# A change to a kernel

A Trainium2 kernel in raw Bass. Each change is traced through the code before it is run; then its result is given, and at the end why.

## The inputs

From the reference program:

~~~python
D_MODEL = 2048
BATCH = 1
SEQ = 256
DEPTH = 1
D_MIX = D_MODEL
D_CONF = D_MIX // 2
D_SC = D_MIX - D_CONF
CONF_KERNEL = 31
SC_KERNEL = 3
D_IN_PROJ = 2 * D_CONF + 3 * D_SC
PEER_HEADS = 8
N_KEYS = 128
N_EXPERTS = N_KEYS * N_KEYS
D_KEY = 256
D_HALF = D_KEY // 2
TOPK_HALF = 16
TOPK = 16
TOKEN_BLOCK = 128
LN_EPS = 1e-5
DEEPNORM_ALPHA = (2.0 * DEPTH) ** 0.25
DEEPNORM_BETA = (8.0 * DEPTH) ** -0.25
kernel_name = 'hybrid_conformer_shortconv_peer_layer'
_drawn_inputs = setup_inputs
def setup_inputs(seed: int = 0) -> dict:
    key = jax.random.key(seed)
    ks = jax.random.split(key, 20)
    f32 = jnp.float32
    L = DEPTH
    def nrm(k, shape, scale):
        return jax.random.normal(k, shape, f32) * scale
    return {
        'x': jax.random.normal(ks[0], (BATCH, SEQ, D_MODEL), f32),
        'w_in': nrm(ks[1], (L, D_MODEL, D_IN_PROJ), D_MODEL ** -0.5),
        'b_in': nrm(ks[2], (L, D_IN_PROJ), 0.02),
        'conf_conv_w': nrm(ks[3], (L, CONF_KERNEL, D_CONF), CONF_KERNEL ** -0.5),
        'conf_conv_b': nrm(ks[4], (L, D_CONF), 0.02),
        'conf_ln_g': 1.0 + nrm(ks[5], (L, D_CONF), 0.02),
        'conf_ln_b': nrm(ks[6], (L, D_CONF), 0.02),
        'sc_conv_w': nrm(ks[7], (L, SC_KERNEL, D_SC), SC_KERNEL ** -0.5),
        'sc_conv_b': nrm(ks[8], (L, D_SC), 0.02),
        'w_out': nrm(ks[9], (L, D_MIX, D_MODEL), D_MIX ** -0.5 * DEEPNORM_BETA),
        'b_out': nrm(ks[10], (L, D_MODEL), 0.02),
        'ln1_g': 1.0 + nrm(ks[11], (L, D_MODEL), 0.02),
        'ln1_b': nrm(ks[12], (L, D_MODEL), 0.02),
        'w_q': nrm(ks[13], (L, D_MODEL, PEER_HEADS * D_KEY), D_MODEL ** -0.5),
        'sub_keys': nrm(ks[14], (L, PEER_HEADS, 2, N_KEYS, D_HALF), D_HALF ** -0.5),
        'peer_u': nrm(ks[15], (L, N_EXPERTS, D_MODEL), D_MODEL ** -0.5),
        'peer_v': nrm(ks[16], (L, N_EXPERTS, D_MODEL), DEEPNORM_BETA),
        'ln2_g': 1.0 + nrm(ks[17], (L, D_MODEL), 0.02),
        'ln2_b': nrm(ks[18], (L, D_MODEL), 0.02),
    }
def setup_inputs(seed=0):
    import zlib
    import numpy as np
    out = dict(_drawn_inputs(seed))
    spreads = {}
    factors = {'conf_ln_g': 2.901, 'conf_ln_b': 3.508, 'sc_conv_b': 2.734, 'ln2_g': 2.826, 'ln2_b': 2.842}
    for name, (base, spread) in spreads.items():
        noise = np.random.default_rng([zlib.crc32(name.encode()), seed]).standard_normal(out[name].shape)
        drawn = base * np.exp(spread * noise) if base else spread * noise
        out[name] = __import__('jax').numpy.asarray(drawn.astype(out[name].dtype))
    for name, factor in factors.items():
        out[name] = (out[name] * factor).astype(out[name].dtype)
    return out
~~~

## The kernel

This version passes the check below. Parts that the changes do not touch are left out, as marked.

~~~python
import concourse.bass as bass
from concourse import mybir
from contextlib import ExitStack
P = 128
T = 256
TB = T // P
D = 2048
KT = D // P
HALF = KT // 2
CONF_TILES = 8
SC_TILES = 8
TAPS = 31
SC_TAPS = 3
HEADS = 8
TOPK = 16
N_KEYS = 128
DCH = 512
NCH = D // DCH
GROUP = 4
GROUPS = N_KEYS // GROUP
QUARTER = 32
GROUPS_Q = QUARTER // GROUP
BATCH = 8
PARTS = 3
ALPHA = 2.0 ** 0.25
EPS = 1e-5
RAW = 4
SPLIT = 4
LEAD = 3
HLEAD = LEAD + 1
AHEAD = 6
UP_FIRST = 8
UP_LOOPS = 8
U_CONF = 0
U_SC = U_CONF + 2 * 2 * CONF_TILES
U_OUT = U_SC + 3 * 2 * SC_TILES
U_Q = U_OUT + NCH * HALF
U_PRE = U_Q + 2 * 2 * HEADS
U_MAIN = U_PRE + AHEAD * GROUP * 2
STEP = 4
GSTEP = GROUP * STEP
U_TAIL = U_MAIN + (GROUPS - AHEAD) * GSTEP
U_END = U_TAIL + AHEAD * 2 * GROUP
X1_ORDER = [(0, 0), (0, 1), (0, 2), (1, 0), (1, 1), (0, 3), (1, 2), (1, 3)]
X1_HALF = 5
LN2_VECTOR = [(0, 0), (0, 1), (1, 0), (1, 1), (1, 2)]
LN2_POOL = [(0, 3), (0, 2), (1, 3)]
PC_B = 0
PC_CW = PC_B + 2 * CONF_TILES + 3 * SC_TILES
PC_CB = PC_CW + CONF_TILES * TAPS
PC_LG = PC_CB + CONF_TILES
PC_LB = PC_LG + CONF_TILES
PC_SW = PC_LB + CONF_TILES
PC_SB = PC_SW + SC_TILES * SC_TAPS
PC_END = PC_SB + SC_TILES
def build(nc, x_t, x_nat, w_in, w_out, w_q, u_w, v_w, params, sub_keys, b_out, ln1_g, ln1_b, ln2_g, ln2_b, out):
# ... lines 57 to 60 left out
    ALU = mybir.AluOpType
    ACT = mybir.ActivationFunctionType
    AX = mybir.AxisListType
    ds = bass.ds
    ctx = ExitStack()
    with ctx:
        def sb(name, shape, dt, where=ctx):
            return where.enter_context(nc.sbuf_tensor(name, shape, dt))
        def sem(name):
            return ctx.enter_context(nc.semaphore(name))
# ... lines 71 to 75 left out
        acc = sb("acc", [P, TB, D], f32)
        iota = sb("iota", [P, P], f32)
        iota_t = sb("iota_t", [P, P, BATCH], bf16)
        ident = sb("ident", [P, P], f32)
        stats = sb("stats", [P, TB, NCH, 6], f32)
        mv = sb("mv", [P, TB, 2], f32)
        rstd = sb("rstd", [P, TB, 1], f32)
        early = ExitStack()
        keys = sb("keys", [P, 2 * HEADS * N_KEYS], f32, early)
        xt_raw = sb("xt_raw", [P, KT, T], f32, early)
        prm = sb("prm", [P, PC_END], f32, early)
        apad = sb("apad", [P, CONF_TILES, TAPS - 1 + T], f32, early)
        cacc = sb("cacc", [P, 2, CONF_TILES, T], f32, early)
        mix_hi = sb("mix_hi", [P, KT, T], f32r, early)
# ... lines 90 to 104 left out
        tab2 = sb("tab2", [P, T], bf16)
        gate_t = sb("gate_t", [P, PARTS, T], bf16)
        gate_r = sb("gate_r", [P, T], f32)
# ... lines 108 to 127 left out
        sel = sb("sel", [P, 3, TB, HEADS, TOPK], f32, route)
# ... lines 129 to 133 left out
        bank = [ctx.enter_context(nc.psum_tensor(f"bank{i}", [P, DCH], f32)) for i in range(8)]
        y_banks = [[bank[6], bank[7]], [bank[4], bank[5]], [bank[1], bank[3]], [bank[0], bank[2]]]
        def x1_bank(b, d):
            return bank[d if b else NCH + d]
# ... lines 138 to 183 left out
        sel_done = sem("sel_done")
        sel_tr = sem("sel_tr")
        tabs_copied = sem("tabs_copied")
        tabs_done = sem("tabs_done")
# ... lines 188 to 194 left out
        cf_done = sem("cf_done")
        chi_done = sem("chi_done")
        clo_done = sem("clo_done")
        acc_done = sem("acc_done")
        ln2_in = sem("ln2_in")
        ln2_rstd = sem("ln2_rstd")
        pool_ln = sem("pool_ln")
        fin = sem("fin")
        fin_pool = sem("fin_pool")
        y0_done = sem("y0_done")
        v0_done = sem("v0_done")
        out_done = sem("out_done")
        block = ctx.enter_context(nc.Block())
        PER_HEAD = 2 * 11 + 2 + 12
        def batches(g, j):
            if isinstance(g, int) and g == 0:
                for r in range(2):
                    n = 2 * j + r
                    yield n + T // BATCH, QUARTER, QUARTER, BATCH * n, n % 2
            else:
                q = (g + 1) // GROUPS_Q + 1
                n = GROUP * ((g + 1) % GROUPS_Q) + j
                yield GROUP * (g + 1) + j + T // BATCH, QUARTER * q, QUARTER * (q % 2), BATCH * n, j % 2
        def wait_lo(engine, u, slot_u):
            slot = slot_u % SPLIT
            engine.wait_ge(lo_done[slot], u - slot + SPLIT)
        def vector_takes(u):
            if U_Q <= u < U_PRE + 2 * UP_FIRST:
                return u % SPLIT == 0 and u != U_Q
            return u % 2 == 0
        @block.sync
        def _(sp):
            def load(slot, src, u=None):
                if u is not None:
                    wait_lo(sp, u - RAW, slot)
                sp.dma_start(raw[:, slot, :], src).then_inc(raw_in[slot], 16)
            def load_x(c):
                sp.dma_start(xt_raw[:, 4 * c:4 * c + 4, :], x_t[:, 4 * c:4 * c + 4, :]).then_inc(xt_in[c], 16)
            load(0, w_in[0])
            load_x(0)
            load_x(1)
            load(1, w_in[1])
            load_x(2)
            load_x(3)
            load(2, w_in[2])
            load(3, w_in[3])
            def stream(src, base, first, end):
                with sp.Fori(first // RAW, end // RAW) as i:
                    for s in range(RAW):
                        load(s, src[RAW * i + s], base + RAW * i + s)
            stream(w_in, 0, RAW, 4 * RAW)
            sp.dma_start(acc[:, :, :], x_nat.rearrange("(b p) d -> p b d", p=P)).then_inc(xn_in, 16)
            stream(w_in, 0, 4 * RAW, 7 * RAW)
            sp.dma_start(bo[:, :], b_out.to_broadcast([P, D])).then_inc(bo_in, 16)
            stream(w_in, 0, 7 * RAW, 10 * RAW)
            sp.dma_start(keys[:, :], sub_keys).then_inc(keys_in, 16)
            stream(w_in, 0, 10 * RAW, U_OUT)
            stream(w_out, U_OUT, 0, U_Q - U_OUT)
            for dst, src in ((ln_g, ln1_g), (ln_b, ln1_b)):
                sp.dma_start(dst, src.to_broadcast([P, D])).then_inc(ln1_in, 16)
            stream(w_q, U_Q, 0, U_PRE - U_Q)
            stream(u_w, U_PRE, 0, U_MAIN - U_PRE)
            with sp.Fori(0, (U_TAIL - U_MAIN) // STEP) as i:
                for s in range(STEP):
                    load(s, v_w[2 * i + s] if s < 2 else u_w[2 * AHEAD * GROUP + 2 * i + s - 2],
                         U_MAIN + STEP * i + s)
            with sp.Fori(0, (U_END - U_TAIL) // RAW) as i:
                for s in range(RAW):
                    load(s, v_w[2 * GROUP * (GROUPS - AHEAD) + RAW * i + s], U_TAIL + RAW * i + s)
            sp.wait_ge(cf_done, 24 * GROUP)
            for dst, src in ((ln2g, ln2_g), (ln2b, ln2_b)):
                sp.dma_start(dst, src.to_broadcast([P, D])).then_inc(ln2_in, 16)
            for n, (b, d) in enumerate(LN2_VECTOR):
                sp.wait_ge(fin, n + 1)
                sp.dma_start(out[b * P:(b + 1) * P, d * DCH:(d + 1) * DCH],
                             acc[:, b, d * DCH:(d + 1) * DCH]).then_inc(out_done, 16)
            sp.wait_ge(out_done, 16 * NCH * TB)
        @block.gpsimd
        def _(pool):
            nc.gpsimd.iota(iota[:, :], [[1, P]], base=0, channel_multiplier=0,
                           allow_small_or_imprecise_dtypes=True).then_inc(iota_done, 1)
            pool.wait_ge(iota_done, 1)
            nc.gpsimd.tensor_copy(iota_t[:, :, :], iota[:, :].unsqueeze(2).to_broadcast([P, P, BATCH]))\
                .then_inc(iota_done, 1)
            nc.gpsimd.memset(ident[:, :], 0.0).then_inc(pool_done, 1)
            nc.gpsimd.memset(ones[:, :], 1.0 / (CONF_TILES * P)).then_inc(pool_done, 1)
            nc.gpsimd.memset(apad[:, :, 0:TAPS - 1], 0.0).then_inc(pool_done, 1)
            nc.gpsimd.memset(scpad[:, 0:SC_TAPS - 1], 0.0).then_inc(pool_done, 1)
            pool.wait_ge(pool_done, 4)
            nc.gpsimd.affine_select(out=ident[:, :], in_=ident[:, :], compare_op=ALU.not_equal, fill=1.0,
                                    base=0, pattern=[[-1, P]], channel_multiplier=1).then_inc(pool_done, 1)
            def stream_rest(first, end):
                assert first % RAW == 0 and end % RAW == 0
                with pool.Fori(first // RAW, end // RAW) as i:
                    for s in range(RAW):
                        if not vector_takes(end - RAW + s):
                            pool.wait_ge(hi_done, RAW * i + s + 1)
                            nc.gpsimd.tensor_tensor(w_lo[s][:, :], raw[:, s, :], w_hi[s][:, :].bitcast(f32),
                                                    ALU.subtract).then_inc(lo_done[s], SPLIT)
            stream_rest(0, U_Q)
            pool.wait_ge(hi_done, U_Q + 1)
            nc.gpsimd.tensor_tensor(w_lo[0][:, :], raw[:, 0, :], w_hi[0][:, :].bitcast(f32),
                                    ALU.subtract).then_inc(lo_done[0], SPLIT)
            stream_rest(U_Q, U_PRE + 2 * UP_FIRST)
            stream_rest(U_PRE + 2 * UP_FIRST, U_END)
            pool.wait_ge(ln2_in, 32)
            for n, (b, d) in enumerate(LN2_POOL):
                pool.wait_ge(ln2_rstd, b + 1)
                sl = slice(d * DCH, (d + 1) * DCH)
                nc.gpsimd.tensor_scalar(acc[:, b, sl], acc[:, b, sl], mv[:, b, 0:1], rstd[:, b, :],
                                        ALU.subtract, ALU.mult).then_inc(pool_ln, 1)
                pool.wait_ge(pool_ln, 2 * n + 1)
                nc.gpsimd.tensor_tensor(acc[:, b, sl], acc[:, b, sl], ln2g[:, sl], ALU.mult).then_inc(pool_ln, 1)
                pool.wait_ge(pool_ln, 2 * n + 2)
                nc.gpsimd.tensor_tensor(acc[:, b, sl], acc[:, b, sl], ln2b[:, sl], ALU.add).then_inc(fin_pool, 1)
        @block.scalar
        def _(act):
            act.dma_start(prm[:, :], params).then_inc(prm_in, 16)
            def hi(u, slot_u):
                act.wait_ge(raw_in[slot_u % RAW], 16 // RAW * (u - slot_u % RAW) + 16)
                if not isinstance(u, int) or u >= SPLIT:
                    act.wait_ge(used, USED0 + u - (SPLIT - 1))
                nc.scalar.activation(w_hi[slot_u % SPLIT][:, :], raw[:, slot_u % RAW, :], ACT.Copy).then_inc(hi_done, 1)
            def x_hi(c):
                act.wait_ge(xt_in[c], 16)
                nc.scalar.activation(xt_hi[:, 4 * c:4 * c + 4, :], xt_raw[:, 4 * c:4 * c + 4, :],
                                     ACT.Copy).then_inc(xhi_done, 1)
            hi(0, 0)
            x_hi(0)
# ... lines 324 to 330 left out
            with act.Fori(0, CONF_TILES // 2) as i:
                for b in range(2):
# ... lines 333 to 338 left out
                    nc.scalar.activation(sig[:, b, :], bank[2 + b][:, 0:T], ACT.Sigmoid,
                                         bias=prm[:, ds(PC_B + 2 * t + 1, 1)]).then_inc(sig_done, 1)
                    hi(u + HLEAD + 3, U_CONF + 4 * b + HLEAD + 3)
            for s in range(2):
                hi(U_SC + HLEAD + s, U_SC + HLEAD + s)
            with act.Fori(0, SC_TILES // 4) as i:
                for b in range(4):
# ... lines 346 to 351 left out
                    nc.scalar.activation(hval[:, b % 2, :], bank[2 + b % 2][:, 0:T], ACT.Identity,
                                         bias=prm[:, ds(PC_B + 2 * CONF_TILES + 3 * t + 1, 1)]).then_inc(h_done, 1)
                    for s in range(5, 8):
                        hi(u + HLEAD + s, U_SC + 6 * b + HLEAD + s)
                    act.wait_ge(sc_step, 5 * t + 5)
                    nc.scalar.activation(mix_hi[:, ds(CONF_TILES + t, 1), :].rearrange("p a t -> p (a t)"), smix[:, :],
                                         ACT.Copy).then_inc(s_hi_done, 1)
            def stream_hi(first, n):
                for u in range(first, first + n):
                    hi(u, u)
# ... lines 362 to 370 left out
            for h in range(2):
                for t in range(4 * h, 4 * h + 4):
                    nc.scalar.activation(cacc[:, 1, t, :], cacc[:, 0, t, :], ACT.Silu,
                                         bias=prm[:, PC_LB + t:PC_LB + t + 1],
                                         scale=prm[:, PC_LG + t:PC_LG + t + 1]).then_inc(silu_done, 1)
                act.wait_ge(silu_done, 4 * h + 4)
                nc.scalar.activation(mix_hi[:, 4 * h:4 * h + 4, :], cacc[:, 1, 4 * h:4 * h + 4, :],
                                     ACT.Copy).then_inc(a_hi_done, 1)
                stream_hi(o + 13 + h, 1)
            stream_hi(o + 15, 13)
            act.wait_ge(ln_var, 1)
            nc.scalar.activation(rstd[:, 0, :], mv[:, 0, 1:2], ACT.Sqrt).then_inc(ln_std, 1)
            stream_hi(o + 28, 4)
            act.wait_ge(ln_var, 2)
            nc.scalar.activation(rstd[:, 1, :], mv[:, 1, 1:2], ACT.Sqrt).then_inc(ln_std, 1)
            for n, (b, d) in enumerate(X1_ORDER):
                act.wait_ge(x1_tr, n + 1)
# ... lines 388 to 390 left out
            with act.Fori(0, HEADS // 2) as i:
                for b in range(4):
# ... lines 393 to 396 left out
                    act.wait_ge(s_ready, SC0 + t)
                    nc.scalar.activation(q_t[b % 2][:, :], bank[b % 2][:, 0:T], ACT.Copy).then_inc(qt_done, 1)
                    hi(u + HLEAD + 1, U_Q + 2 * b + HLEAD + 1)
            def gelu(c, bank_no, u_next, again=True):
                act.wait_ge(used, USED0 + u_next)
                if again:
                    act.wait_ge(clo_done, c - AHEAD * GROUP + 1)
                nc.scalar.activation(stash[:, ds(c % (AHEAD * GROUP), 1), :].rearrange("p a t -> p (a t)"),
                                     bank[bank_no][:, 0:T], ACT.Gelu).then_inc(gelu_done, 1)
            def gates_out(m, slot, t0, b):
                act.wait_ge(g_done, m + 1)
                nc.scalar.activation(gates[:, ds(slot, QUARTER), ds(t0, BATCH)].rearrange("p e t -> p t e"),
                                     bank[2 + b][:, :].rearrange("p (t w e) -> p t w e", w=2, e=QUARTER)[:, :, 0, :],
                                     ACT.Copy).then_inc(gates_up, 1)
            def coef_hi(c, r, j):
                act.wait_ge(cf_done, c + 1)
                nc.scalar.activation(c_hi[r][:, j, :],
                                     stash[:, ds(c % (AHEAD * GROUP), 1), :].rearrange("p a t -> p (a t)"),
                                     ACT.Copy).then_inc(chi_done, 1)
            for c in range(UP_FIRST):
                stream_hi(U_PRE + 2 * c + HLEAD, 2)
                if c == 3:
                    act.wait_ge(rt_exp_in, 1)
                    nc.scalar.activation(sel[:, 2], sel[:, 2], ACT.Exp).then_inc(rt_exp, 1)
                gelu(c, c % 2, U_PRE + 2 * c + 2, False)
            act.wait_ge(sel_tr, 1)
            nc.scalar.activation(gate_t[:, 0, :], bank[5][:, 0:T], ACT.Copy).then_inc(tabs_copied, 1)
            with act.Fori(0, UP_LOOPS) as i:
                u = U_PRE + 2 * UP_FIRST + 4 * i + HLEAD
                ur = U_PRE + 2 * UP_FIRST + HLEAD
                for n in range(4):
                    m = 4 * i + n
                    gates_out(m, 0, BATCH * m, n % 2)
                    hi(u + n, ur + n)
                    if n % 2:
                        gelu(UP_FIRST + 2 * i + n // 2, n // 2, u - HLEAD + n + 1, False)
            for c in range(GROUP):
                coef_hi(c, 0, c)
            def group(g, par, ups, builds):
                for j in range(GROUP):
                    if ups:
                        u, ur = U_MAIN + GSTEP * g + STEP * j, U_MAIN + STEP * j
                    else:
                        u, ur = U_TAIL + 2 * GROUP * (g - GROUPS + AHEAD) + 2 * j, U_TAIL + 2 * j
                    if not (isinstance(g, int) and g == GROUPS - 1):
                        coef_hi(GROUP * (g + 1) + j, (par + 1) % 2, j)
                    n = STEP if ups else 2
                    for s in range(n):
                        if s == n - 1 and builds:
                            for m, _, slot, t0, r in batches(g, j):
                                gates_out(m, slot, t0, r)
                        if not (isinstance(u, int) and u + HLEAD + s >= U_END):
                            hi(u + HLEAD + s, ur + HLEAD + s)
                    if ups:
                        gelu(GROUP * (g + AHEAD) + j, j % 2, u + STEP)
# ... lines 452 to 456 left out
                group(g, g % 2, True, False)
            with act.Fori((GROUPS - AHEAD) // 2, GROUPS // 2 - 1) as p:
                for b in range(2):
                    group(2 * p + b, b, False, False)
            for g in range(GROUPS - 2, GROUPS):
                group(g, g % 2, False, False)
            for b in range(TB):
                act.wait_ge(ln_var, TB + b + 1)
                nc.scalar.activation(rstd[:, b, :], mv[:, b, 1:2], ACT.Sqrt).then_inc(ln_std, 1)
            for n, (b, d) in enumerate(LN2_POOL):
                act.wait_ge(fin_pool, n + 1)
                act.dma_start(out[b * P:(b + 1) * P, d * DCH:(d + 1) * DCH],
                              acc[:, b, d * DCH:(d + 1) * DCH]).then_inc(out_done, 16)
        @block.vector
        def _(dve):
            tt = nc.vector.tensor_tensor
            ts = nc.vector.tensor_scalar
            stt = nc.vector.scalar_tensor_tensor
            def lo(u, slot_u):
                if vector_takes(slot_u):
                    dve.wait_ge(hi_done, u + 1)
                    tt(w_lo[slot_u % SPLIT][:, :], raw[:, slot_u % RAW, :], w_hi[slot_u % SPLIT][:, :].bitcast(f32),
                       ALU.subtract).then_inc(lo_done[slot_u % SPLIT], SPLIT)
            def stream_lo(first, n):
                for u in range(first, first + n):
                    lo(u, u)
# ... lines 483 to 485 left out
            def x_lo(c):
                dve.wait_ge(xhi_done, c + 1)
                tt(xt_lo[:, 4 * c:4 * c + 4, :], xt_raw[:, 4 * c:4 * c + 4, :],
                   xt_hi[:, 4 * c:4 * c + 4, :].bitcast(f32), ALU.subtract).then_inc(xlo_done, 1)
            lo(0, 0)
            for c in range(4):
# ... lines 492 to 495 left out
            def tap(t, k, first_wait):
                a = apad[:, ds(t, 1), k:k + T]
                w = prm[:, ds(PC_CW + TAPS * t + k, 1)]
                s = cacc[:, k % 2, ds(t, 1), :]
                dve.wait_ge(taps_done, TAPS0 + first_wait)
                if k == 0:
                    i = ts(s, a, w, prm[:, ds(PC_CB + t, 1)], ALU.mult, ALU.add)
                elif k == 1:
                    i = ts(s, a, w, None, ALU.mult)
                else:
                    i = stt(s, a, w, s, ALU.mult, ALU.add)
                i.then_inc(taps_done, 1)
            chain = [0]
            def link(ins):
                chain[0] += 1
                ins.then_inc(ln_chain, 1)
                return chain[0]
            def chunk(b, d):
                return acc[:, b, d * DCH:(d + 1) * DCH]
            def add_chunk(b, d, psum):
                return link(tt(chunk(b, d), psum[:, :], chunk(b, d), ALU.add))
            def chunk_stats(b, d, added):
                dve.wait_ge(ln_chain, added)
                return link(nc.vector.bn_stats(stats[:, b, d, :], chunk(b, d)))
            def moments(b):
                dve.wait_ge(ln_chain, chain[0])
                dve.wait_ge(ln_chain, link(nc.vector.bn_aggr(mv[:, b, :],
                                                             stats[:, b, :, :].rearrange("p c s -> p (c s)"))))
                nc.vector.tensor_scalar_add(mv[:, b, 1:2], mv[:, b, 1:2], EPS).then_inc(ln_var, 1)
            def inverse(b, count):
                dve.wait_ge(ln_std, count)
                return link(nc.vector.reciprocal(rstd[:, b, :], rstd[:, b, :]))
            def centre(b, d, g):
                return link(stt(chunk(b, d), chunk(b, d), mv[:, b, 0:1], g[:, d * DCH:(d + 1) * DCH],
                                ALU.subtract, ALU.mult))
            def scale(b, d, b_, needs, done):
                dve.wait_ge(ln_chain, needs)
                stt(chunk(b, d), chunk(b, d), rstd[:, b, :], b_[:, d * DCH:(d + 1) * DCH],
                    ALU.mult, ALU.add).then_inc(done, 1)
            def x1_lo(n):
                b, d = X1_ORDER[n]
                dve.wait_ge(x1hi_done, n + 1)
                tt(xt_lo[:, 4 * d:4 * d + 4, b * P:(b + 1) * P], x1_bank(b, d)[:, :].rearrange("p (k t) -> p k t", t=P),
                   xt_hi[:, 4 * d:4 * d + 4, b * P:(b + 1) * P].bitcast(f32), ALU.subtract).then_inc(x1lo_done, 1)
# ... lines 540 to 560 left out
            LO_AT = (1, 4, 7, 10, 13, H2 - 1)
            MIX_AT = 9
# ... lines 563 to 660 left out
            NEG = -3.0e38
# ... lines 662 to 715 left out
            R = [PER_HEAD * (HEADS + 1)]
            def link_rt(ins):
                R[0] += 1
                ins.then_inc(rt, 1)
            lo_units = [u for u in range(U_PRE + 5, U_PRE + 2 * UP_FIRST + LEAD) if vector_takes(u)]
            def lo_next_unit():
                u = lo_units.pop(0)
                lo(u, u)
            dve.wait_ge(rt, R[0])
            tt(sel[:, 2], tv[:, :, :, :], tv[:, :, :, 0:1].to_broadcast([P, TB, HEADS, TOPK]),
               ALU.subtract).then_inc(rt_exp_in, 1)
            link_rt(nc.vector.tensor_single_scalar(tab_u[:, 0], tci[:, :, :, :], 4, ALU.logical_shift_right))
            link_rt(nc.vector.tensor_single_scalar(tab_u[:, 1], tci[:, :, :, :], 15, ALU.bitwise_and))
# ... lines 729 to 733 left out
            def matches(n):
                half, b = decodes[n]
                link_rt(tt(eq[n % 2][:, :, :, :], tab_f[:, half, b].unsqueeze(2).to_broadcast([P, HEADS, TOPK, TOPK]),
                        iota16[:, :, :].unsqueeze(1).to_broadcast([P, HEADS, TOPK, TOPK]), ALU.is_equal))
# ... lines 738 to 762 left out
            tt(sel[:, 2], sel[:, 2], ssum[:, :, :].unsqueeze(3).to_broadcast([P, TB, HEADS, TOPK]),
               ALU.mult).then_inc(sel_done, 1)
            while lo_units:
                lo_next_unit()
            dve.wait_ge(sel_tr, 1)
            nc.vector.tensor_copy(tab1[:, :], bank[4][:, 0:T]).then_inc(tabs_done, 1)
            nc.vector.tensor_copy(tab2[:, :], bank[4][:, T:2 * T]).then_inc(tabs_done, 1)
            dve.wait_ge(tabs_copied, 1)
            tt(gate_r[:, :], bank[5][:, 0:T], gate_t[:, 0, :], ALU.subtract).then_inc(tabs_done, 1)
            dve.wait_ge(tabs_done, 3)
            nc.vector.tensor_copy(gate_t[:, 1, :], gate_r[:, :]).then_inc(tabs_done, 1)
            dve.wait_ge(tabs_done, 4)
            tt(gate_t[:, 2, :], gate_r[:, :], gate_t[:, 1, :], ALU.subtract).then_inc(tabs_done, 1)
            dve.wait_ge(tabs_done, 5)
            def onehot2(m, key0, t0):
                if not (isinstance(m, int) and m == 0):
                    dve.wait_ge(oh_chain, m)
                tt(oh2[:, :, :], iota_t[:, ds(key0, QUARTER), :],
                   tab2[:, ds(t0, BATCH)].unsqueeze(1).to_broadcast([P, QUARTER, BATCH]), ALU.is_equal)\
                    .then_inc(oh_first, 1)
            def onehot1(m, t0, b):
                if not (isinstance(m, int) and m < 2):
                    dve.wait_ge(g_done, m - 1)
                tt(oh1[b][:, :, :], iota_t[:, :, :],
                   tab1[:, ds(t0, BATCH)].unsqueeze(1).to_broadcast([P, P, BATCH]), ALU.is_equal).then_inc(oh_done, 1)
            def gated(m, t0, b):
                dve.wait_ge(oh_first, m + 1)
                tt(oh2g[b][:, :, :, :], oh2[:, :, :].unsqueeze(1).to_broadcast([P, PARTS, QUARTER, BATCH]),
                   gate_t[:, :, ds(t0, BATCH)].unsqueeze(2).to_broadcast([P, PARTS, QUARTER, BATCH]),
                   ALU.mult).then_inc(oh_chain, 1)
            def build(m, key0, t0, b):
                onehot2(m, key0, t0)
                onehot1(m, t0, b)
                gated(m, t0, b)
            def gates_add(m, slot, t0, b):
                dve.wait_ge(gates_up, m + 1)
                sl = gates[:, ds(slot, QUARTER), ds(t0, BATCH)].rearrange("p e t -> p t e")
                tt(sl, bank[2 + b][:, :].rearrange("p (t w e) -> p t w e", w=2, e=QUARTER)[:, :, 1, :], sl,
                   ALU.add).then_inc(gates_done, 1)
            build(0, 0, 0, 0)
            build(1, 0, BATCH, 1)
            def up_pair(i):
                u = U_PRE + 2 * UP_FIRST + 4 * i + LEAD
                ur = U_PRE + 2 * UP_FIRST + LEAD
                for n in range(4):
                    m = 4 * i + n
                    gates_add(m, 0, BATCH * m, n % 2)
                    if not isinstance(m, int) or m + 2 < T // BATCH:
                        build(m + 2, 0, BATCH * (m + 2), n % 2)
                    lo(u + n, ur + n)
            with dve.Fori(0, UP_LOOPS - 1) as i:
                up_pair(i)
            up_pair(UP_LOOPS - 1)
            def stashed(c):
                return stash[:, ds(c % (AHEAD * GROUP), 1), :].rearrange("p a t -> p (a t)")
            def coef(c, slot, gates_needed):
                dve.wait_ge(gelu_done, c + 1)
                dve.wait_ge(gates_done, GATES0 + gates_needed)
                tt(stashed(c), stashed(c), gates[:, ds(slot, 1), :].rearrange("p a t -> p (a t)"),
                   ALU.mult).then_inc(cf_done, 1)
            def coef_lo(c, r, j):
                dve.wait_ge(chi_done, c + 1)
                tt(c_lo[r][:, j, :], stashed(c), c_hi[r][:, j, :].bitcast(f32), ALU.subtract).then_inc(clo_done, 1)
            dve.wait_ge(xres_done, 3)
            for c in range(GROUP):
                coef(c, c, T // BATCH)
            for c in range(GROUP):
                coef_lo(c, 0, c)
            for n in range(2):
                build(T // BATCH + n, QUARTER, BATCH * n, n)
            def add_v(u_next, c, b2):
                dve.wait_ge(used, USED0 + u_next)
                for b in range(TB):
                    sl = acc[:, b, c * DCH:(c + 1) * DCH]
                    i = tt(sl, bank[4 + 2 * (b2 % 2) + b][:, :], sl, ALU.add)
                i.then_inc(acc_done, 1)
            def group(g, par, ups, builds):
                g_last = isinstance(g, int) and g == GROUPS - 1
                more = not g_last
                for j in range(GROUP):
                    if ups:
                        u, ur = U_MAIN + GSTEP * g + STEP * j, U_MAIN + STEP * j
                    else:
                        u, ur = U_TAIL + 2 * GROUP * (g - GROUPS + AHEAD) + 2 * j, U_TAIL + 2 * j
                    c = GROUP * (g + 1) + j
                    turn = list(batches(g, j)) if builds else []
                    if isinstance(g, int) and g == 0:
                        coef(c, GROUP + j, T // BATCH)
                        lo(u + LEAD, ur + LEAD)
                        coef_lo(c, 1, j)
                        for s in range(1, 3):
                            lo(u + LEAD + s, ur + LEAD + s)
                        add_v(u + 2, j, j)
                        for m, key0, slot, t0, r in turn:
                            gates_add(m, slot, t0, r)
                            if m + 2 < 2 * GROUP + T // BATCH:
                                build(m + 2, key0, t0 + 2 * BATCH, r)
                        lo(u + LEAD + 3, ur + LEAD + 3)
                        continue
                    m, key0, slot, t0, r = turn[0] if builds else (None,) * 5
                    def split(s):
                        if not (isinstance(u, int) and u + LEAD + s >= U_END):
                            lo(u + LEAD + s, ur + LEAD + s)
                    if more:
                        coef(c, GROUP * ((g + 1) % (2 * GROUPS_Q)) + j, (T // BATCH) * ((g + 1) // GROUPS_Q + 1))
                    if builds:
                        onehot2(m, key0, t0)
                    split(0)
                    if more:
                        coef_lo(c, (par + 1) % 2, j)
                    if builds:
                        onehot1(m, t0, j % 2)
                    split(1)
                    if builds:
                        gated(m, t0, j % 2)
                    if ups:
                        split(2)
                    if g_last and j == GROUP - 1:
                        dve.wait_ge(v0_done, 1)
                        chunk_stats(0, j, add_chunk(0, j, bank[4 + 2 * (j % 2)]))
                        continue
                    add_v(u + 2, j, j)
                    if g_last:
                        dve.wait_ge(acc_done, GROUP * g + j + 1)
                        for b in range(TB):
                            chunk_stats(b, j, chain[0])
                    if ups:
                        split(3)
                    if builds:
                        gates_add(m, slot, t0, j % 2)
# ... lines 893 to 926 left out
        def _(pe):
            mm = nc.tensor.matmul
            def stationary_unit(u, slot_u, half, dst, x_ready=None):
                wait_lo(pe, u, slot_u)
                hi_w, lo_w = w_hi[slot_u % SPLIT], w_lo[slot_u % SPLIT]
                for k in range(HALF):
                    kk = HALF * half + k
                    if x_ready and k % 4 == 0:
                        pe.wait_ge(x_ready, kk // 4 + 1)
                    sl = slice(k * P, (k + 1) * P)
                    st, en = half == 0 and k == 0, half == 1 and k == HALF - 1
                    mm(dst, hi_w[:, sl], xt_hi[:, kk, :], start=st, stop=False)
                    mm(dst, hi_w[:, sl], xt_lo[:, kk, :], start=False, stop=False)
                    i = mm(dst, lo_w[:, sl], xt_hi[:, kk, :], start=False, stop=en)
                i.then_inc(used, 1)
# ... lines 942 to 949 left out
            with pe.Fori(0, SC_TILES // 4) as i:
                for b in range(4):
# ... lines 952 to 955 left out
                    for w in range(3):
                        for h in range(2):
                            n = 6 * b + 2 * w + h
                            stationary_unit(U_SC + 24 * i + n, U_SC + n, h, bank[2 * w + b % 2][:, 0:T])
            def out_units(u0, k0, d, first, last):
                whole = not (last and d == NCH - 1)
                for n, blocks in [(n, [0, 1]) for n in range(4)] if whole else [(n, [b]) for b in (0, 1) for n in range(4)]:
                    wait_lo(pe, u0 + n, u0 + n)
                    hi_w, lo_w = w_hi[(u0 + n) % SPLIT], w_lo[(u0 + n) % SPLIT]
                    for k in range(2):
                        kk = k0 + 2 * n + k
                        if u0 < U_OUT + 4:
                            pe.wait_ge(s_done, S0 + kk - CONF_TILES + 1)
                        if u0 == U_OUT + 4 * NCH and k == 0:
                            pe.wait_ge(a_lo_done, n // 2 + 1)
                        st, en = first and n == 0 and k == 0, last and n == 3 and k == 1
                        w1, w2 = hi_w[:, k * DCH:(k + 1) * DCH], lo_w[:, k * DCH:(k + 1) * DCH]
                        for b in blocks:
                            a1, a2 = mix_hi[:, kk, b * P:(b + 1) * P], mix_lo[:, kk, b * P:(b + 1) * P]
                            dst = y_banks[d][b][:, :]
                            mm(dst, a1, w1, start=st, stop=False)
                            mm(dst, a1, w2, start=False, stop=False)
                            i = mm(dst, a2, w1, start=False, stop=en)
                    if 1 in blocks:
                        i.then_inc(used, 1)
                    elif n == 3:
                        i.then_inc(y0_done, 1)
# ... lines 983 to 992 left out
            i.then_inc(var_done, 1)
            pe.wait_ge(veps_done, 1)
            out_units(U_OUT + 12, CONF_TILES, 3, True, False)
            for d in range(NCH):
                out_units(U_OUT + 16 + 4 * d, 0, d, False, True)
            pe.wait_ge(pool_done, 5)
            for n, (b, d) in enumerate(X1_ORDER):
                pe.wait_ge(x1_done, n + 1)
                for k in range(4):
                    i = nc.tensor.transpose(x1_bank(b, d)[:, k * P:(k + 1) * P],
                                            acc[:, b, d * DCH + k * P:d * DCH + (k + 1) * P], ident[:, :])
                i.then_inc(x1_tr, 1)
            pe.wait_ge(keys_in, 16)
            def scores(t, b4, h_pair):
                pe.wait_ge(qt_done, t + 1)
                pe.wait_ge(rt, PER_HEAD * (2 * h_pair + b4 // 2) + 11 * (b4 % 2) + 6)
                for b in range(TB):
                    i = mm(bank[2 + b4 % 2][:, b * P:(b + 1) * P], q_t[b4 % 2][:, b * P:(b + 1) * P],
                           keys[:, ds(N_KEYS * t, N_KEYS)], start=True, stop=True)
                i.then_inc(s_ready, 1)
            def q_tiles(i, last):
                for b4 in range(4):
                    n = 2 * b4
                    stationary_unit(U_Q + 8 * i + n + 1, U_Q + n + 1, 1, bank[b4 % 2][:, 0:T])
                    if not (last and b4 == 3):
                        stationary_unit(U_Q + 8 * i + n + 2, U_Q + n + 2, 0, bank[(b4 + 1) % 2][:, 0:T])
                    scores(4 * i + b4, b4, i)
            pe.wait_ge(x1lo_done, X1_HALF)
            stationary_unit(U_Q, U_Q, 0, bank[0][:, 0:T])
            pe.wait_ge(x1lo_done, 8)
            with pe.Fori(0, HEADS // 2 - 1) as i:
                q_tiles(i, False)
            q_tiles(HEADS // 2 - 1, True)
            def up(c, c_ring, u, ur, between=None):
                if not (isinstance(c, int) and c < 2):
                    pe.wait_ge(gelu_done, c - 1)
                for h in range(2):
                    stationary_unit(u + h, ur + h, h, bank[c_ring % 2][:, 0:T])
                    if h == 0 and between:
                        between()
            for c in range(UP_FIRST):
                up(c, c, U_PRE + 2 * c, U_PRE + 2 * c)
            pe.wait_ge(sel_done, 1)
            for w in range(3):
                dst = bank[4 + w // 2]
                for b in range(TB):
                    i = nc.tensor.transpose(dst[:, (w % 2) * T + b * P:(w % 2) * T + (b + 1) * P],
                                            sel[:, w, b].rearrange("p h k -> p (h k)"), ident[:, :])
            i.then_inc(sel_tr, 1)
            def gate_batch(m, b):
                pe.wait_ge(oh_done, m + 1)
                pe.wait_ge(oh_chain, m + 1)
                if not (isinstance(m, int) and m < 2):
                    pe.wait_ge(gates_done, GATES0 + m - 1)
                for t in range(BATCH):
                    mm(bank[2 + b][:, 2 * t * QUARTER:2 * (t + 1) * QUARTER], oh1[b][:, :, t],
                       oh2g[b][:, 0:2, :, t].rearrange("p w e -> p (w e)"), start=True, stop=False)
                    i = mm(bank[2 + b][:, 2 * t * QUARTER:(2 * t + 1) * QUARTER], oh1[b][:, :, t],
                           oh2g[b][:, 2, :, t], start=False, stop=True)
                i.then_inc(g_done, 1)
            with pe.Fori(0, UP_LOOPS) as i:
                for b in range(2):
                    gate_batch(4 * i + 2 * b, 0)
                    up(UP_FIRST + 2 * i + b, b, U_PRE + 2 * UP_FIRST + 4 * i + 2 * b, U_PRE + 2 * UP_FIRST + 2 * b,
                       lambda: gate_batch(4 * i + 2 * b + 1, 1))
            def down(n, par, j, u, ur, free):
                if free:
                    pe.wait_ge(acc_done, n - 1)
                last = isinstance(n, int) and n == GROUPS * GROUP - 1
                for h, blocks in ((0, [0]), (1, [0]), (0, [1]), (1, [1])) if last else ((0, [0, 1]), (1, [0, 1])):
                    wait_lo(pe, u + h, ur + h)
                    if j == 0:
                        pe.wait_ge(clo_done, n + 2 * h + 2)
# ... lines 1066 to 1079 left out
            def group(g, par, ups, builds):
                first = isinstance(g, int) and g == 0
                for j in range(GROUP):
                    if ups:
                        u, ur = U_MAIN + GSTEP * g + STEP * j, U_MAIN + STEP * j
                    else:
                        u, ur = U_TAIL + 2 * GROUP * (g - GROUPS + AHEAD) + 2 * j, U_TAIL + 2 * j
                    down(GROUP * g + j, par % 2, j, u, ur, not (first and j < 2))
                    turn = list(batches(g, j)) if builds else []
                    if len(turn) == 2:
                        gate_batch(turn[0][0], turn[0][4])
                    if ups:
                        up(GROUP * (g + AHEAD) + j, j, u + 2, ur + 2,
                           (lambda: gate_batch(turn[-1][0], turn[-1][4])) if builds else None)
# ... lines 1094 to 1104 left out
_OUT_SHAPE = (1, T, D)
def kernel(**inputs):
# ... lines 1107 to 1113 left out
    def stationary_units(w):
        n = w.shape[1] // P
        return w.reshape(2, HALF, P, n, P).transpose(3, 0, 2, 1, 4)
# ... lines 1117 to 1142 left out
    for name, value in laid.items():
        value = _np.ascontiguousarray(value)
        arrays[f"in_{name}_dram"] = value
        args.append(nc.dram_tensor(f"in_{name}_dram", value.shape, _mybir.dt.from_np(value.dtype),
                                   kind="ExternalInput").ap())
    args.append(nc.dram_tensor("out_dram", _OUT_SHAPE[1:], _mybir.dt.float32, kind="ExternalOutput").ap())
# ... lines 1149 to 1152 left out
~~~

## The check

Each version is built for the chip and then run in the instruction-level simulator with its race detector on. The run must end, and the outputs must be finite and agree with the reference within bounds. A version can fail by a data race, a semaphore race, a deadlock, NaN or inf, wrong values, a read of memory that it has not written, or a refusal by the build. The simulator fills memory that was never written with NaN and refuses most reads of bytes that still belong to an earlier tile.

## Change 1, to the kernel above

~~~diff
--- before.py
+++ after.py
@@ -80,6 +80,7 @@
         stats = sb("stats", [P, TB, NCH, 6], f32)
         mv = sb("mv", [P, TB, 2], f32)
         rstd = sb("rstd", [P, TB, 1], f32)
+        neg_mean = sb("neg_mean", [P, TB, 1], f32)
         early = ExitStack()
         keys = sb("keys", [P, 2 * HEADS * N_KEYS], f32, early)
         xt_raw = sb("xt_raw", [P, KT, T], f32, early)
@@ -198,6 +199,8 @@
         acc_done = sem("acc_done")
         ln2_in = sem("ln2_in")
         ln2_rstd = sem("ln2_rstd")
+        neg_done = sem("neg_done")
+        normed = sem("normed")
         pool_ln = sem("pool_ln")
         fin = sem("fin")
         fin_pool = sem("fin_pool")
@@ -299,13 +302,10 @@
             stream_rest(U_PRE + 2 * UP_FIRST, U_END)
             pool.wait_ge(ln2_in, 32)
             for n, (b, d) in enumerate(LN2_POOL):
-                pool.wait_ge(ln2_rstd, b + 1)
                 sl = slice(d * DCH, (d + 1) * DCH)
-                nc.gpsimd.tensor_scalar(acc[:, b, sl], acc[:, b, sl], mv[:, b, 0:1], rstd[:, b, :],
-                                        ALU.subtract, ALU.mult).then_inc(pool_ln, 1)
-                pool.wait_ge(pool_ln, 2 * n + 1)
+                pool.wait_ge(normed, 2 * n + 2)
                 nc.gpsimd.tensor_tensor(acc[:, b, sl], acc[:, b, sl], ln2g[:, sl], ALU.mult).then_inc(pool_ln, 1)
-                pool.wait_ge(pool_ln, 2 * n + 2)
+                pool.wait_ge(pool_ln, n + 1)
                 nc.gpsimd.tensor_tensor(acc[:, b, sl], acc[:, b, sl], ln2b[:, sl], ALU.add).then_inc(fin_pool, 1)
         @block.scalar
         def _(act):
@@ -414,24 +414,31 @@
                                      stash[:, ds(c % (AHEAD * GROUP), 1), :].rearrange("p a t -> p (a t)"),
                                      ACT.Copy).then_inc(chi_done, 1)
             for c in range(UP_FIRST):
-                stream_hi(U_PRE + 2 * c + HLEAD, 2)
+                stream_hi(U_PRE + 2 * c + HLEAD, 1)
+                if c == UP_FIRST - 1:
+                    act.wait_ge(sel_tr, 1)
+                    nc.scalar.activation(gate_t[:, 0, :], bank[5][:, 0:T], ACT.Copy).then_inc(tabs_copied, 1)
+                    nc.scalar.activation(tab2[:, :], bank[4][:, T:2 * T], ACT.Copy).then_inc(tabs_copied, 1)
+                stream_hi(U_PRE + 2 * c + HLEAD + 1, 1)
                 if c == 3:
                     act.wait_ge(rt_exp_in, 1)
                     nc.scalar.activation(sel[:, 2], sel[:, 2], ACT.Exp).then_inc(rt_exp, 1)
                 gelu(c, c % 2, U_PRE + 2 * c + 2, False)
-            act.wait_ge(sel_tr, 1)
-            nc.scalar.activation(gate_t[:, 0, :], bank[5][:, 0:T], ACT.Copy).then_inc(tabs_copied, 1)
-            with act.Fori(0, UP_LOOPS) as i:
+            def up_pair(i, last):
                 u = U_PRE + 2 * UP_FIRST + 4 * i + HLEAD
                 ur = U_PRE + 2 * UP_FIRST + HLEAD
                 for n in range(4):
                     m = 4 * i + n
                     gates_out(m, 0, BATCH * m, n % 2)
+                    if last and n == 3:
+                        for c in range(GROUP):
+                            coef_hi(c, 0, c)
                     hi(u + n, ur + n)
                     if n % 2:
                         gelu(UP_FIRST + 2 * i + n // 2, n // 2, u - HLEAD + n + 1, False)
-            for c in range(GROUP):
-                coef_hi(c, 0, c)
+            with act.Fori(0, UP_LOOPS - 1) as i:
+                up_pair(i, False)
+            up_pair(UP_LOOPS - 1, True)
             def group(g, par, ups, builds):
                 for j in range(GROUP):
                     if ups:
@@ -460,9 +467,22 @@
                     group(2 * p + b, b, False, False)
             for g in range(GROUPS - 2, GROUPS):
                 group(g, g % 2, False, False)
+            n_normed = 0
             for b in range(TB):
                 act.wait_ge(ln_var, TB + b + 1)
                 nc.scalar.activation(rstd[:, b, :], mv[:, b, 1:2], ACT.Sqrt).then_inc(ln_std, 1)
+                nc.scalar.activation(neg_mean[:, b, :], mv[:, b, 0:1], ACT.Copy, scale=-1.0).then_inc(neg_done, 1)
+                act.wait_ge(neg_done, b + 1)
+                mine = [d for block, d in LN2_POOL if block == b]
+                for d in mine:
+                    nc.scalar.activation(acc[:, b, d * DCH:(d + 1) * DCH], acc[:, b, d * DCH:(d + 1) * DCH],
+                                         ACT.Identity, bias=neg_mean[:, b, :]).then_inc(normed, 1)
+                    n_normed += 1
+                    act.wait_ge(ln2_rstd, b + 1)
+                    act.wait_ge(normed, n_normed)
+                    nc.scalar.activation(acc[:, b, d * DCH:(d + 1) * DCH], acc[:, b, d * DCH:(d + 1) * DCH],
+                                         ACT.Copy, scale=rstd[:, b, :]).then_inc(normed, 1)
+                    n_normed += 1
             for n, (b, d) in enumerate(LN2_POOL):
                 act.wait_ge(fin_pool, n + 1)
                 act.dma_start(out[b * P:(b + 1) * P, d * DCH:(d + 1) * DCH],
@@ -766,14 +786,14 @@
                 lo_next_unit()
             dve.wait_ge(sel_tr, 1)
             nc.vector.tensor_copy(tab1[:, :], bank[4][:, 0:T]).then_inc(tabs_done, 1)
-            nc.vector.tensor_copy(tab2[:, :], bank[4][:, T:2 * T]).then_inc(tabs_done, 1)
             dve.wait_ge(tabs_copied, 1)
             tt(gate_r[:, :], bank[5][:, 0:T], gate_t[:, 0, :], ALU.subtract).then_inc(tabs_done, 1)
+            dve.wait_ge(tabs_done, 2)
+            nc.vector.tensor_copy(gate_t[:, 1, :], gate_r[:, :]).then_inc(tabs_done, 1)
             dve.wait_ge(tabs_done, 3)
-            nc.vector.tensor_copy(gate_t[:, 1, :], gate_r[:, :]).then_inc(tabs_done, 1)
+            tt(gate_t[:, 2, :], gate_r[:, :], gate_t[:, 1, :], ALU.subtract).then_inc(tabs_done, 1)
             dve.wait_ge(tabs_done, 4)
-            tt(gate_t[:, 2, :], gate_r[:, :], gate_t[:, 1, :], ALU.subtract).then_inc(tabs_done, 1)
-            dve.wait_ge(tabs_done, 5)
+            dve.wait_ge(tabs_copied, 2)
             def onehot2(m, key0, t0):
                 if not (isinstance(m, int) and m == 0):
                     dve.wait_ge(oh_chain, m)
@@ -806,10 +826,13 @@
                 ur = U_PRE + 2 * UP_FIRST + LEAD
                 for n in range(4):
                     m = 4 * i + n
+                    if m_last := isinstance(m, int) and m == T // BATCH - 1:
+                        lo(u + n, ur + n)
                     gates_add(m, 0, BATCH * m, n % 2)
                     if not isinstance(m, int) or m + 2 < T // BATCH:
                         build(m + 2, 0, BATCH * (m + 2), n % 2)
-                    lo(u + n, ur + n)
+                    if not m_last:
+                        lo(u + n, ur + n)
             with dve.Fori(0, UP_LOOPS - 1) as i:
                 up_pair(i)
             up_pair(UP_LOOPS - 1)
@@ -824,10 +847,11 @@
                 dve.wait_ge(chi_done, c + 1)
                 tt(c_lo[r][:, j, :], stashed(c), c_hi[r][:, j, :].bitcast(f32), ALU.subtract).then_inc(clo_done, 1)
             dve.wait_ge(xres_done, 3)
-            for c in range(GROUP):
-                coef(c, c, T // BATCH)
-            for c in range(GROUP):
-                coef_lo(c, 0, c)
+            for c in range(0, GROUP, 2):
+                for n in range(c, c + 2):
+                    coef(n, n, T // BATCH)
+                for n in range(c, c + 2):
+                    coef_lo(n, 0, n)
             for n in range(2):
                 build(T // BATCH + n, QUARTER, BATCH * n, n)
             def add_v(u_next, c, b2):
@@ -996,12 +1020,15 @@
             for d in range(NCH):
                 out_units(U_OUT + 16 + 4 * d, 0, d, False, True)
             pe.wait_ge(pool_done, 5)
-            for n, (b, d) in enumerate(X1_ORDER):
+            def transpose_x1(n):
+                b, d = X1_ORDER[n]
                 pe.wait_ge(x1_done, n + 1)
                 for k in range(4):
                     i = nc.tensor.transpose(x1_bank(b, d)[:, k * P:(k + 1) * P],
                                             acc[:, b, d * DCH + k * P:d * DCH + (k + 1) * P], ident[:, :])
                 i.then_inc(x1_tr, 1)
+            for n in range(X1_HALF):
+                transpose_x1(n)
             pe.wait_ge(keys_in, 16)
             def scores(t, b4, h_pair):
                 pe.wait_ge(qt_done, t + 1)
@@ -1019,6 +1046,8 @@
                     scores(4 * i + b4, b4, i)
             pe.wait_ge(x1lo_done, X1_HALF)
             stationary_unit(U_Q, U_Q, 0, bank[0][:, 0:T])
+            for n in range(X1_HALF, TB * NCH):
+                transpose_x1(n)
             pe.wait_ge(x1lo_done, 8)
             with pe.Fori(0, HEADS // 2 - 1) as i:
                 q_tiles(i, False)
@@ -1030,15 +1059,16 @@
                     stationary_unit(u + h, ur + h, h, bank[c_ring % 2][:, 0:T])
                     if h == 0 and between:
                         between()
+            def transpose_selections():
+                pe.wait_ge(sel_done, 1)
+                for w in range(3):
+                    dst = bank[4 + w // 2]
+                    for b in range(TB):
+                        i = nc.tensor.transpose(dst[:, (w % 2) * T + b * P:(w % 2) * T + (b + 1) * P],
+                                                sel[:, w, b].rearrange("p h k -> p (h k)"), ident[:, :])
+                i.then_inc(sel_tr, 1)
             for c in range(UP_FIRST):
-                up(c, c, U_PRE + 2 * c, U_PRE + 2 * c)
-            pe.wait_ge(sel_done, 1)
-            for w in range(3):
-                dst = bank[4 + w // 2]
-                for b in range(TB):
-                    i = nc.tensor.transpose(dst[:, (w % 2) * T + b * P:(w % 2) * T + (b + 1) * P],
-                                            sel[:, w, b].rearrange("p h k -> p (h k)"), ident[:, :])
-            i.then_inc(sel_tr, 1)
+                up(c, c, U_PRE + 2 * c, U_PRE + 2 * c, transpose_selections if c == UP_FIRST - 1 else None)
             def gate_batch(m, b):
                 pe.wait_ge(oh_done, m + 1)
                 pe.wait_ge(oh_chain, m + 1)
~~~

### Trace

1. Hunks in order.
- a. New SBUF tensor `neg_mean` [P, 2, 1] f32.
- b. New semaphores `neg_done`, `normed`.
- c. Pool LN2: `tensor_scalar` and the `ln2_rstd` wait go; the multiply waits `normed >= 2n+2`, the add `pool_ln >= n+1`.
- d. ACT first up loop: the `gate_t[:,0]` copy (bank5) and a new `tab2` copy (bank4, columns 256:512) move into trip c=7, between two `hi` calls; both increment `tabs_copied`.
- e. ACT `up_pair`: last trip peeled; `coef_hi(0..3)` move ahead of `hi(u+3)`.
- f. ACT LN2: `neg_mean`, Identity with bias, Copy with `scale=rstd` on `acc`.
- g. DVE: `tab2` copy removed, `tabs_done` counts lowered by one, new wait `tabs_copied >= 2`.
- h. DVE `up_pair`: `lo` before `gates_add` at m=31.
- i. DVE `coef`/`coef_lo` in pairs.
- j. PE: x1 transposes 5..7 move behind `stationary_unit(U_Q, ...)` into bank0.
- k. PE: selection transposes become the `between` of `up(7)`.

2. Constants. U_SC=32, U_OUT=80, U_Q=112, U_PRE=144, U_MAIN=192. LEAD=3, HLEAD=4.

3. Hunks a, f, operands. The tensor adds 8 bytes per partition. `neg_mean[:, b]` is written by ACT after `ln_var >= TB+b+1`, which `moments` raises after `bn_aggr` wrote the mean. It is read as bias after `act.wait_ge(neg_done, b + 1)`. The Trainium skill, "ScalarE: Activation LUTs", states that scale and bias may be immediates or per-partition pointer operands. Whether the builder accepts a pointer scale together with `ACT.Copy`, the Trainium skill does not say; nothing printed refuses it.

4. Hunks c, f, counts. LN2_POOL = (0,3), (0,2), (1,3). ACT: b=0, mine=[3,2]: `normed` 1,2 for chunk (0,3), 3,4 for (0,2); b=1: 5,6 for (1,3). Pool waits 2, 4, 6 in the same order. Each scale activation waits `normed >= n_normed` (1, 3, 5) for its own Identity, and `ln2_rstd >= b+1` for the reciprocal. `pool_ln` now gets one increment per n, so the waits 1, 2, 3 match. The Identity overwrites `acc` after `ln_var`, hence after `bn_stats` read the chunk. The DVE lines that raise `ln2_rstd` (893 to 926) are left out. The printed counts agree.

5. Hunk j. X1_ORDER[0..4] use `x1_bank` = bank4, 5, 6, 0, 1; entries 5..7 are (0,3), (1,2), (1,3), so bank7, 2, 3. The half-0 unit reads `xt_*[:, 0:8]`, that is d=0,1 for both blocks, all among the first five. It writes bank0 after `x1lo_done >= 5`, so the reader of x1_bank(1,0) is done. Could the earlier unit stall? `wait_lo(pe, 112)`: `vector_takes(112)` is false, Pool computes it after `hi_done >= 113`. ACT issues `hi(112)` in `stream_hi(o + 28, 4)` or in left-out lines 388 to 390; the value of `o` is not printed, so this stays undecided. The transposes target banks 7, 2, 3, not bank0, so the open accumulation keeps its bits.

6. Hunks d, k, progress. PE `up(7)`: unit 158, then `sel_done >= 1`, transposes, `sel_tr`, unit 159. Unit 158 needs `hi(158)`, issued at c=5. ACT at c=7: `hi(162)` waits `used >= USED0+159`, met once unit 158 ends; then `sel_tr`; then `hi(163)`, which needs unit 159. `sel_done` needs `rt_exp` (ACT, c=3). DVE's `lo_units` in 149..162 with `vector_takes`: 152, 156, 160, 162. `lo(160)` needs `hi(160)` (c=6); `lo(162)` needs `hi(162)`, issued before ACT's `sel_tr` wait and before PE's `sel_done` wait is needed. No cycle forms even if all four pop ahead of `sel_done`. The transposes write bank4 and bank5 while `up(7)` accumulates in bank1.

7. Hunks d, g, PSUM bank4. PE writes sel w=0 to bank4[:, 0:256], w=1 to bank4[:, 256:512], w=2 to bank5[:, 0:256]. Before the change DVE alone read bank4. Now:
- DVE: `dve.wait_ge(sel_tr, 1)`, then `tensor_copy(tab1, bank[4][:, 0:T])`.
- ACT: `act.wait_ge(sel_tr, 1)`, the bank5 copy, then `activation(tab2, bank[4][:, T:2 * T], ACT.Copy)`.
Is there an order between these two reads? ACT has no wait on `tabs_done` and none on anything DVE raises after `sel_done`. DVE waits `tabs_copied >= 1` only after its `tab1` copy, and `>= 2` later still; those order later DVE work behind ACT, not the `tab1` copy against the `tab2` copy. Both cover all 128 partitions. The Trainium skill, "PSUM — Partial Sum Buffer", states that two different engines on one bank and quadrant collide, ScalarE read against VectorE read included, even on disjoint columns. DVE may also be delayed by `lo(162)`, which depends on `hi(162)` just ahead of ACT's copies, so the two reads can truly overlap. This is an unordered cross-engine pair on bank4: a bank conflict.

8. Hunks d, g, bank5 and counts. ACT reads bank5 and raises `tabs_copied` to 1; DVE reads bank5 after `wait_ge(tabs_copied, 1)`. Two increments now feed this semaphore, both from ACT; the PSUM page of the Trainium skill calls the ScalarE queue strict FIFO, so value 1 belongs to the `gate_t` copy. `tabs_done`: tab1=1, `gate_r`=2, `gate_t[:,1]`=3, `gate_t[:,2]`=4; waits 2, 3, 4 fit. `onehot2` reads `tab2` after `tabs_copied >= 2`, which covers the new writer.

9. Hunks e, h, i, last trip i=7. ACT u=160+28+4=192. n=3: `gates_out(31)` needs `g_done >= 32`; PE issues `gate_batch(31)` after unit 190. Then `coef_hi(0)` needs `cf_done >= 1`. DVE u=191: m=31 does `lo(194)` first, needing `hi(194)`, issued by ACT at n=2 and needing unit 191-1... `used >= USED0+191`, i.e. unit 190, done. Then `gates_add(31)`, then `coef(0)`, `coef(1)` needing `gelu_done >= 2` and all 32 gate batches. ACT runs `coef_hi(0)`, `coef_hi(1)`; DVE `coef_lo(0)`, `(1)`, `coef(2)`, `(3)`; ACT `coef_hi(2)`, `(3)`, then `hi(195)` and `gelu(23)`. PE unit 191 needs only `hi(191)` and Pool's subtraction. The chain has no cycle. `cf_done`, `chi_done`, `clo_done` still count c in order 0..3.

10. Weighing. The semaphore counts close in steps 4, 6, 8 and 9. Open points are the pointer scale on Copy (a possible refusal) and the place of `hi(112)` (a possible stall), neither shown by printed lines. The bank4 pair of step 7 has no ordering on any schedule and comes well before LN2. The forecast is a failure by PSUM bank conflict between DVE's `tab1` copy and ACT's `tab2` copy.

Verdict before the run: it fails with a data race (chance of passing: 14 in 100).

### Result

The version failed with a data race.

~~~text
PsumBankConflict: PSUM bank conflict (core 0): Activation READ(bank4) and the earlier DVE READ(bank4) both use PSUM bank 4, partitions 0-31, and nothing orders them: the earlier instruction is DVE instruction #758 and engine Activation is only synchronized with DVE instructions through #756.
Prior Instruction I-5085 : DVE TensorCopy wait:S[sel_tr]>=1 out=[dt.bfloat16@tab1_set:[[256, 128], [1, 256]]] in=[dt.float32@bank4_set:[[512, 128], [1, 256]]]  update:S[tabs_done]++1
Current Instruction I-1176 : ACT Activation out=[dt.bfloat16@tab2_set:[[256, 128], [1, 256]]] in=[dt.float32@bank4_set+256:[[512, 128], [1, 256]], 0, 1, 0] func=ActivationFunctionType.Copy  update:S[tabs_copied]++1
~~~

## Trying a fix

Step 7 found it: Prior I-5085 is DVE's `tab1` copy of bank4 columns 0:256, Current I-1176 ACT's `tab2` copy from column 256. ACT is synchronized only through DVE #756, and the `tab1` copy is #758. ACT must wait for `tabs_done` before its bank4 read.

~~~diff
--- before.py
+++ after.py
@@ -419,4 +419,5 @@
                     act.wait_ge(sel_tr, 1)
                     nc.scalar.activation(gate_t[:, 0, :], bank[5][:, 0:T], ACT.Copy).then_inc(tabs_copied, 1)
+                    act.wait_ge(tabs_done, 1)
                     nc.scalar.activation(tab2[:, :], bank[4][:, T:2 * T], ACT.Copy).then_inc(tabs_copied, 1)
                 stream_hi(U_PRE + 2 * c + HLEAD + 1, 1)
~~~

The first `tabs_done` increment comes from the `tab1` copy, so the bank4 reads become ordered. DVE reaches that copy after `lo(162)` and `sel_tr`, and `hi(162)` precedes ACT's wait, so no cycle forms. `gate_r` needs only `tabs_copied` 1, raised before the new wait. No count or space changes. The remaining risk is a hidden fault in the later peeled trip or in the LN2 lines, part of which is left out. Chance of passing: 83 in 100.

The patched version passed the check.

The pass confirms that one wait orders the two bank4 reads and that no second fault follows in the simulator; the patched version was not run on a chip. The patch is a cure, and the `tab2` copy stays on ACT. It gives up any overlap of ACT's `tab2` copy and the following `hi(163)` with DVE's `tab1` copy. "ACT must wait for `tabs_done`" is too strong: DVE's copy could instead wait for `tabs_copied >= 2`. No hunk was tested alone.

## Why change 1 failed

The Trainium skill, "PSUM — Partial Sum Buffer", gives the rule: two different engines must not access one bank and quadrant at once, read against read and disjoint columns included. Before the change DVE made both copies out of bank4, so one engine's queue kept them apart.

A chip would be harmed whenever the two reads overlap in time: that page reports a collision error and mostly wrong data for colliding readers.

The trace in hindsight. Step 7 decided it and holds.

Two doubts are settled for the simulator. The patched version keeps `ACT.Copy` with `scale=rstd[:, b, :]` (step 3) and passes, so the build accepts it. It also keeps the order of step 5 and ends, so `hi(112)` causes no stall.

Steps 4 and 5 rested in part on left-out lines and said so. Step 8 took FIFO queue order as the order of the two `tabs_copied` increments; the patched version keeps that count, which settles it for the simulator only.

To carry over. When a PSUM read moves from one engine to another, list every other engine's access to the same bank and 32-partition quadrant, whatever the columns, and find the chain of waits that orders each pair. A wait on the same producer semaphore does not order two readers against each other.
